# A change to a kernel

A Trainium2 kernel in Tile. Each change is traced through the code before it is run; then its result is given, and at the end why.

## The inputs

From the reference program:

~~~python
D_MODEL = 1024
BATCH = 1
SEQ = 1024
DEPTH = 2
CTX_LEN = 256
GRID_W = 64
MIX_WIDTH = D_MODEL
ATTN_HEADS = 4
ATTN_QK_DIM = 64
ATTN_V_DIM = 2 * ATTN_QK_DIM
Q_W = ATTN_HEADS * 2 * ATTN_QK_DIM
ATTN_WIDTH = ATTN_HEADS * ATTN_V_DIM
CONV_WIDTH = MIX_WIDTH - ATTN_WIDTH
CONV_GROUPS = 8
CONV_K = 3
K_OFF = Q_W
V_OFF = 2 * Q_W
B_OFF = V_OFF + ATTN_WIDTH
C_OFF = B_OFF + CONV_WIDTH
X_OFF = C_OFF + CONV_WIDTH
EVEN_IN = X_OFF + CONV_WIDTH
CHUNK = 128
CMLP_GROUPS = 4
CMLP_WIDTH = MIX_WIDTH
N_EXPERTS = 16
EXPERT_HIDDEN = D_MODEL
CAPACITY_FACTOR = 2
ROPE_THETA = 10000.0
NORM_EPS = 1e-6
Q_BLOCK = 128
N_EVEN = (DEPTH + 1) // 2
N_ODD = DEPTH // 2
kernel_name = "hybrid_diffattn_shortconv_chunkmlp_ecmoe_dit"
_first_inputs = setup_inputs
~~~

The reference program's inputs, by name, type and shape:

~~~text
x: float32 [1, 1024, 1024]
c: float32 [1, 1024]
ctx: float32 [1, 256, 1024]
c_ctx: float32 [1024]
w_mod: float32 [2, 1024, 6144]
b_mod: float32 [2, 6144]
norm1: float32 [2, 1024]
norm2: float32 [2, 1024]
even_w_in: float32 [1, 1024, 3072]
even_lambda: float32 [1, 4, 64]
even_subln: float32 [1, 128]
even_conv_w: float32 [1, 3, 512]
odd_w_in: float32 [1, 1024, 2048]
odd_v_norm: float32 [1, 1024]
odd_w_s: float32 [1, 4, 128, 128]
odd_b_s: float32 [1, 4, 128]
w_out: float32 [2, 1024, 1024]
w_router: float32 [2, 1024, 16]
w_gate: float32 [2, 16, 1024, 1024]
w_up: float32 [2, 16, 1024, 1024]
w_down: float32 [2, 16, 1024, 1024]
final_norm: float32 [1024]
~~~

## The kernel

This version passes the check below. Parts that the changes do not touch are left out, as marked.

~~~python
from contextlib import ExitStack
import concourse.bass as bass
import concourse.tile as tile
from concourse import mybir
F32 = mybir.dt.float32
F32R = mybir.dt.float32r
BF = mybir.dt.bfloat16
I32 = mybir.dt.int32
AF = mybir.ActivationFunctionType
OP = mybir.AluOpType
AX = mybir.AxisListType
PSUM = bass.MemoryType.PSUM
DRAM = bass.MemoryType.DRAM
P = 128
D = 1024
KC = 8
SEQ = 1024
NT = 8
CTX = 256
NCT = 2
HEADS = 4
NE = 16
CAP = 128
EPS = 1e-6
ARENA = 52 * 1024 - 64
SHAPES = {
    "sizes": (D, SEQ, CTX),
}
class Buf:
    def __init__(self, arena, off, words, ap):
        self.arena, self.off, self.words, self.ap = arena, off, words, ap
    def free(self):
        self.arena.release(self.off, self.words)
    def alias(self, shape, dt):
        return self.arena.view(self.off, shape, dt)
    def __getitem__(self, k):
        return self.ap[k]
class Arena:
    def __init__(self, nc, ctx, words):
        self.nc = nc
        self.base = (nc.sbuf_base + 63) // 64 * 64
        ctx.enter_context(nc.sbuf_tensor("arena", [P, words], F32))
        self.count = 0
        self.segs = [[0, words, 0]]
        self.clock = 0
        self.zone = {}
    def _find(self, words, lo, hi, at=False):
        grid = min(words & -words, 1024)
        best = None
        segs = [[max(s, lo), min(s + n, hi), t] for s, n, t in self.segs if s < hi and s + n > lo]
        for i, (first, last, _) in enumerate(segs):
            for start in range(lo if at else (first + grid - 1) // grid * grid, last, grid):
                stamp, end = 0, start
                for s, e, t in segs[i:]:
                    if (s != end and end != start) or end - start >= words:
                        break
                    stamp, end = max(stamp, t), e
                if end - start >= words and (best is None or (stamp, start) < best):
                    best = (stamp, start)
        return best
    @staticmethod
    def words(shape, dt):
        n = 1
        for s in shape:
            n *= s
        return n, ((n if dt != BF else (n + 1) // 2) + 15) // 16 * 16
    def room(self, shape, zone):
        return self._find(self.words(shape, F32)[1], *self.zone[zone]) is not None
    def alloc(self, shape, dt=F32, zone="work", at=None):
        n, words = self.words(shape, dt)
        if zone == "work" and words <= 64:
            zone = "tiny"
        if at is not None:
            best = self._find(words, at, at + words, True)
        else:
            best = self._find(words, *self.zone[zone])
        if best is None:
            raise RuntimeError(f"no room for {words} in {zone} {at} {self.zone.get(zone)}: {self.segs}")
        off = best[1]
        self._take(off, words)
        ap = self.view(off, shape, dt)
        return Buf(self, off, words, ap)
    def view(self, off, shape, dt):
        n, _ = self.words(shape, dt)
        self.count += 1
        t = self.nc.alloc_sbuf_tensor_at(f"buf{self.count}", [P, n], dt, offset=self.base + 4 * off)
        ap = t.ap()
        names = "abcd"[:len(shape)]
        if len(shape) > 1:
            ap = ap.rearrange(f"p ({' '.join(names)}) -> p {' '.join(names)}", **dict(zip(names, shape)))
        return ap
    def _take(self, off, words):
        out = []
        for s, n, t in self.segs:
            e = s + n
            if e <= off or s >= off + words:
                out.append([s, n, t])
                continue
            if s < off:
                out.append([s, off - s, t])
            if e > off + words:
                out.append([off + words, e - off - words, t])
        self.segs = out
    def release(self, off, words):
        self.clock += 1
        self.segs.append([off, words, self.clock])
        self.segs.sort()
class Net:
    def __init__(self, tc, ctx, a, out, manual=False):
# ... lines 110 to 112 left out
        ps = ctx.enter_context(tc.tile_pool(name="ps", bufs=1, space=PSUM))
        dr = ctx.enter_context(tc.tile_pool(name="dr", bufs=1, space=DRAM))
        self.A = Arena(self.nc, ctx, ARENA)
        self.PS = ps.tile([P, 8, 512], F32, name="psum")
        self.X = dr.tile([SEQ, D], F32, name="xbuf")
        self.H2 = dr.tile([SEQ, D], F32, name="h2buf")
        self.QD = dr.tile([NT, P, HEADS, 3, P], F32, name="qbuf")
        self.MD = dr.tile([NT, P, KC, 2, P], F32, name="mixbuf")
        self.MR = dr.tile([2, 4, D], F32, name="modrows")
        self.dbg = {}
    def bank(self, b, n=1):
        return self.PS[:, b:b + n, :].rearrange("p a b -> p (a b)")
    def split(self, hi, lo, src):
        self.nc.scalar.copy(hi, src)
        self.nc.vector.tensor_tensor(out=lo, in0=src, in1=hi.bitcast(F32), op=OP.subtract)
    def bcast_load(self, dst, src_row, n):
        self.nc.sync.dma_start(dst, bass.AP(tensor=src_row.tensor, offset=src_row.offset,
                                            ap=[[0, P], [1, n]]))
    def rsqrt(self, dst, ss, scale, n):
        nc, A = self.nc, self.A
        w = A.alloc([3, n])
        v, i, t = w[:, 0], w[:, 1], w[:, 2]
        nc.vector.tensor_scalar(v, ss, scale, EPS, op0=OP.mult, op1=OP.add)
        nc.vector.tensor_scalar(i.bitcast(I32), v.bitcast(I32), 1, None, op0=OP.logical_shift_right)
        nc.vector.tensor_scalar(dst.bitcast(I32), i.bitcast(I32), -1.0, float(0x5F3759DF),
                                op0=OP.mult, op1=OP.add)
        for _ in range(3):
            nc.vector.tensor_tensor(out=t, in0=dst, in1=dst, op=OP.mult)
            nc.vector.scalar_tensor_tensor(t, t, -0.5, v, op0=OP.mult, op1=OP.mult)
            nc.vector.scalar_tensor_tensor(dst, t, 1.5, dst, op0=OP.add, op1=OP.mult)
        w.free()
    def constants(self):
        nc, A, a = self.nc, self.A, self.a
        self.ident = A.alloc([P], zone="const")
        ij = A.alloc([P])
        nc.gpsimd.iota(ij.ap.bitcast(I32), pattern=[[1, P]], base=0, channel_multiplier=-1)
        nc.vector.tensor_scalar(self.ident.ap, ij.ap.bitcast(I32), 0.0, None, op0=OP.is_equal)
        self.before = A.alloc([P], BF, zone="const")
        nc.vector.tensor_scalar(self.before.ap, ij.ap.bitcast(I32), 0.0, None, op0=OP.is_gt)
        ij.free()
        self.ones = A.alloc([P], BF, zone="const")
        nc.vector.memset(self.ones.ap, 1.0)
        self.onec = A.alloc([1], zone="const")
        nc.vector.memset(self.onec.ap, 1.0)
        self.iota = A.alloc([P], zone="const")
        nc.gpsimd.iota(self.iota.ap, pattern=[[1, P]], base=0, channel_multiplier=0,
                       allow_small_or_imprecise_dtypes=True)
        self.part = A.alloc([1], zone="const")
        nc.gpsimd.iota(self.part.ap, pattern=[[0, 1]], base=0, channel_multiplier=1,
                       allow_small_or_imprecise_dtypes=True)
        rows = A.alloc([P])
        nc.vector.memset(rows.ap, 0.0)
        def put(r, n, ap):
            nc.sync.dma_start(rows[r:r + n, :], ap)
        put(0, 8, a["c"].rearrange("o (k p) -> (o k) p", p=P))
        put(8, 8, a["c_ctx"].rearrange("(k p) -> k p", p=P))
        put(16, 16, a["norm1"].rearrange("l (k p) -> (l k) p", p=P))
        put(32, 12, a["even_conv_w"].rearrange("o i (k p) -> (o i k) p", p=P))
        put(44, 1, a["even_subln"])
        for l in range(2):
            put(48 + 16 * l, 16, a["b_mod"][l, 0:2 * D].rearrange("(k p) -> k p", p=P))
        pt = self.bank(7)[:, :P]
        nc.tensor.transpose(pt, rows.ap, self.ident.ap)
        self.cols = A.alloc([P], zone="const")
        nc.scalar.copy(self.cols.ap, pt)
        rows.free()
        self.sc = A.alloc([2, KC], zone="const")
        nc.scalar.activation(self.sc.ap, self.cols[:, 0:16].rearrange("p (s k) -> p s k", s=2), AF.Silu)
        self.subln = A.alloc([1], zone="const")
        nc.vector.tensor_scalar(self.subln.ap, self.cols[:, 44:45], 1.0 - 0.2, None, op0=OP.mult)
        lam = A.alloc([4, 64])
        self.bcast_load(lam.ap, a["even_lambda"], 256)
        pr = A.alloc([2, 64])
        v = lam.ap.rearrange("p (a b) n -> p a b n", a=2)
        nc.vector.tensor_tensor(out=pr.ap, in0=v[:, :, 0], in1=v[:, :, 1], op=OP.mult)
        s2 = A.alloc([2])
        nc.vector.tensor_reduce(out=s2.ap, in_=pr.ap, axis=AX.X, op=OP.add)
        e2 = A.alloc([2])
        nc.scalar.activation(e2.ap, s2.ap, AF.Exp)
        self.neglam = A.alloc([1], zone="const")
        nc.vector.tensor_tensor(out=self.neglam.ap, in0=e2[:, 1:2], in1=e2[:, 0:1], op=OP.subtract)
        nc.vector.tensor_scalar(self.neglam.ap, self.neglam.ap, -0.2, None, op0=OP.add)
        for b in (lam, pr, s2, e2):
            b.free()
    def first_mods(self):
        nc, A, a = self.nc, self.A, self.a
        pm = self.bank(6)[:, :32].rearrange("p (n s) -> p n s", s=2)
        tiles = []
        for b in range(8):
            w = A.alloc([KC, 256], zone="big")
            nc.sync.dma_start(w.ap, a["w_mod"][0].rearrange("(k p) n -> p k n", p=P)[:, :, b * 256:(b + 1) * 256])
            tiles.append(w)
        for b in range(8):
            for j in range(2):
                for k in range(KC):
                    nc.tensor.matmul(pm[:, 2 * b + j, :], tiles[b][:, k, j * P:(j + 1) * P], self.sc[:, :, k],
                                     start=(k == 0), stop=(k == KC - 1))
            tiles[b].free()
        m = A.alloc([16, 2])
        nc.vector.tensor_tensor(out=m.ap, in0=pm, in1=self.cols[:, 48:64, None].to_broadcast([P, 16, 2]), op=OP.add)
        self.shift, self.scale = {}, {}
        for s in range(2):
            sh, sc = A.alloc([KC], zone="const"), A.alloc([KC], zone="const")
            nc.vector.tensor_copy(sh.ap, m[:, 0:8, s])
            nc.vector.scalar_tensor_tensor(sc.ap, m[:, 8:16, s], 1.0, self.cols[:, 16:24], op0=OP.add, op1=OP.mult)
            self.shift[0, s], self.scale[0, s] = sh, sc
        m.free()
    def late_mods(self):
        nc, A, a = self.nc, self.A, self.a
        passes = ((0, 2 * D), (0, 4 * D), (1, 0), (1, 2 * D), (1, 4 * D))
        steps = [(l, c0, k, c) for l, c0 in passes for k in range(KC) for c in (0, D)]
        tiles, accs = {}, {}
        def fetch(i):
            if i >= len(steps):
                return
            l, c0, k, c = steps[i]
            w = A.alloc([D])
            nc.sync.dma_start(w.ap, a["w_mod"][l, k * P:(k + 1) * P, c0 + c:c0 + c + D])
            tiles[i] = w
        for i in range(2):
            fetch(i)
        for i, (l, c0, k, c) in enumerate(steps):
            if k == 0 and c == 0:
                acc = A.alloc([2 * D])
                nc.vector.memset(acc.ap, 0.0)
                nc.sync.dma_start(acc[0:1, :], a["b_mod"][l:l + 1, c0:c0 + 2 * D])
            fetch(i + 2)
            w = tiles.pop(i)
            nc.vector.scalar_tensor_tensor(acc[:, c:c + D], w.ap, self.sc[:, 0, k:k + 1], acc[:, c:c + D],
                                           op0=OP.mult, op1=OP.add)
            w.free()
            yield
            if k < KC - 1 or c == 0:
                continue
            if c0:
                for j in range(4):
                    pr = self.bank(7)[0:1, :]
                    nc.tensor.matmul(pr, self.onec.ap, acc[:, j * 512:(j + 1) * 512], start=True, stop=True)
                    row = A.alloc([512])
                    cols = slice((j % 2) * 512, (j % 2 + 1) * 512)
                    if c0 == 4 * D and j < 2:
                        g = A.alloc([512])
                        nc.sync.dma_start(g[0:1, :], a["norm2"][l:l + 1, cols])
                        nc.vector.scalar_tensor_tensor(row[0:1, :], pr, 1.0, g[0:1, :], op0=OP.add, op1=OP.mult)
                        g.free()
                    else:
                        nc.scalar.copy(row[0:1, :], pr)
                    nc.gpsimd.dma_start(self.MR[l:l + 1, (c0 - 2 * D) // D + j // 2, cols], row[0:1, :])
                    row.free()
                    yield
            else:
                pc = self.bank(7)[:, :16]
                for j in range(16):
                    nc.tensor.matmul(pc[:, j:j + 1], acc[:, j * P:(j + 1) * P], self.onec.ap, start=True, stop=True)
                sh, sc = self.shift[1, 0], self.scale[1, 0]
                nc.vector.tensor_copy(sh.ap, pc[:, 0:8])
                nc.vector.scalar_tensor_tensor(sc.ap, pc[:, 8:16], 1.0, self.cols[:, 24:32], op0=OP.add, op1=OP.mult)
                yield
            acc.free()
    def xn_tile(self, src, dst, banks):
        nc, A = self.nc, self.A
        x = A.alloc([D])
        nc.sync.dma_start(x.ap, src)
        sq = A.alloc([D])
        st = A.alloc([2])
        nc.scalar.activation(sq.ap, x.ap, AF.Square, accum_out=st[:, 0:1])
        self.rsqrt(st[:, 1:2], st[:, 0:1], 1.0 / D, 1)
        nc.vector.tensor_scalar(sq.ap, x.ap, st[:, 1:2], None, op0=OP.mult)
        pt = self.bank(banks, 2).rearrange("p (k n) -> p k n", k=KC)
        for k in range(KC):
            nc.tensor.transpose(pt[:, k, :], sq[:, k * P:(k + 1) * P], self.ident.ap)
        nc.scalar.copy(dst, pt)
        for b in (x, sq, st):
            b.free()
    def modulate(self, hi, lo, xn, scale, shift, n):
        nc, A = self.nc, self.A
        for k in range(KC):
            t = A.alloc([n])
            nc.scalar.activation(hi[:, k], xn[:, k], AF.Identity, bias=shift[:, k:k + 1], scale=scale[:, k:k + 1])
            nc.vector.tensor_scalar(t.ap, xn[:, k], scale[:, k:k + 1], shift[:, k:k + 1], op0=OP.mult, op1=OP.add)
            nc.vector.tensor_tensor(out=lo[:, k], in0=t.ap, in1=hi[:, k].bitcast(F32), op=OP.subtract)
            t.free()
    def conv_weights(self, cc):
        nc, A, a = self.nc, self.A, self.a
        w = {}
        for name, off in (("c", 2048), ("x", 2560), ("b", 1536)):
            raw = A.alloc([KC, P], zone="big")
            nc.sync.dma_start(raw.ap, a["even_w_in"][0].rearrange("(k p) n -> p k n", p=P)
                              [:, :, off + cc * P:off + (cc + 1) * P])
            hi, lo = A.alloc([KC, P], F32R, zone="big"), A.alloc([KC, P], F32R, zone="big")
            self.split(hi.ap, lo.ap, raw.ap)
            raw.free()
            w[name] = (hi, lo)
        return w
    def fmm(self, out, w, hT, n0, n):
        nc = self.nc
        (wh, wl), (hh, hl) = w, hT
        for k in range(KC):
            r = slice(n0, n0 + n)
            nc.tensor.matmul(out, wl[:, k, :], hh[:, k, r], start=(k == 0), stop=False)
            nc.tensor.matmul(out, wh[:, k, :], hl[:, k, r], start=False, stop=False)
            nc.tensor.matmul(out, wh[:, k, :], hh[:, k, r], start=False, stop=(k == KC - 1))
    def conv(self, cc, w, step):
        nc, A = self.nc, self.A
        bk = {"c": 0, "x": 2, "b": 4}
        for name in ("c", "x", "b"):
            for blk in range(2):
                self.fmm(self.bank(bk[name] + blk), w[name], self.hT, blk * 512, 512)
                step()
        gc = A.alloc([SEQ])
        nc.scalar.copy(gc.ap, self.bank(0, 2))
        u = A.alloc([SEQ])
        nc.vector.tensor_tensor(out=u.ap, in0=self.bank(2, 2), in1=gc.ap, op=OP.mult)
        y = gc
        cw = [self.cols[:, 32 + 4 * i + cc:33 + 4 * i + cc] for i in range(3)]
        nc.vector.tensor_scalar(y.ap, u.ap, cw[1], None, op0=OP.mult)
        nc.vector.scalar_tensor_tensor(y[:, 1:], u[:, :-1], cw[0], y[:, 1:], op0=OP.mult, op1=OP.add)
        nc.vector.scalar_tensor_tensor(y[:, :-1], u[:, 1:], cw[2], y[:, :-1], op0=OP.mult, op1=OP.add)
        nc.vector.tensor_tensor(out=y.ap, in0=self.bank(4, 2), in1=y.ap, op=OP.mult)
        m = A.alloc([2, SEQ], F32R)
        self.split(m[:, 0], m[:, 1], y.ap)
        for i in range(2):
            nc.gpsimd.dma_start(self.MD[:, :, HEADS + cc, i, :].rearrange("t p n -> p t n"),
                                m[:, i].bitcast(F32).rearrange("p (t n) -> p t n", t=NT))
        for b in (gc, u, m):
            b.free()
        for hi, lo in w.values():
            hi.free()
            lo.free()
    def head_weights(self, off, zone="big"):
        nc, A, a = self.nc, self.A, self.a
        raw = A.alloc([KC, P], zone=zone)
        nc.sync.dma_start(raw.ap, a["even_w_in"][0].rearrange("(k p) n -> p k n", p=P)[:, :, off:off + P])
        hi, lo = A.alloc([KC, P], F32R, zone=zone), A.alloc([KC, P], F32R, zone=zone)
        self.split(hi.ap, lo.ap, raw.ap)
        raw.free()
        return hi, lo
    def rope(self, dst, src, blk, scale):
        nc, A = self.nc, self.A
        r = slice(blk * 512, (blk + 1) * 512)
        kf = A.alloc([512])
        rot = A.alloc([512])
        nc.scalar.activation(kf.ap, src, AF.Copy, scale=scale)
        nc.vector.stream_shuffle(rot.ap, kf.ap, [(i + 16) % 32 for i in range(32)])
        nc.vector.tensor_tensor(out=rot.ap, in0=rot.ap, in1=self.sin[:, r], op=OP.mult)
        nc.vector.tensor_tensor(out=kf.ap, in0=kf.ap, in1=self.cos[:, r], op=OP.mult)
        nc.vector.tensor_tensor(out=dst, in0=kf.ap, in1=rot.ap, op=OP.add)
        kf.free()
        rot.free()
    def q_pass(self, h, w, step):
        nc, A = self.nc, self.A
        for blk in range(2):
            b = self.bank(2 * (h % 2) + blk)
            self.fmm(b, w, self.hT, blk * 512, 512)
            q = A.alloc([512])
            self.rope(q.ap, b, blk, 0.125)
            o = A.alloc([4, 3, P], F32R)
            q4 = q.ap.rearrange("p (t n) -> p t n", t=4)
            for m in range(2):
                s, d = slice(64 * m, 64 * m + 64), slice(64 - 64 * m, 128 - 64 * m)
                nc.scalar.copy(o[s, :, m, :], q4[s])
                nc.scalar.copy(o[d, :, m, :], q4[s])
                nc.vector.tensor_tensor(out=o[s, :, 2, :], in0=q4[s], in1=o[s, :, m, :].bitcast(F32), op=OP.subtract)
            nc.gpsimd.dma_start(self.QD[blk * 4:blk * 4 + 4, :, h].rearrange("t p i n -> p t i n"), o.ap.bitcast(F32))
            q.free()
            o.free()
            step()
        for x in w:
            x.free()
    def v_pass(self, w):
        nc = self.nc
        wh, wl = w
        for t in range(NT + NCT):
            hh, hl = self.hT if t < NT else self.cT
            r = slice((t % NT) * P, (t % NT + 1) * P)
            b = self.bank(4 + t % 2)
            for k in range(KC):
                nc.tensor.matmul(b, hl[:, k, r], wh[:, k, :], start=(k == 0), stop=False)
                nc.tensor.matmul(b, hh[:, k, r], wl[:, k, :], start=False, stop=False)
                nc.tensor.matmul(b, hh[:, k, r], wh[:, k, :], start=False, stop=(k == KC - 1))
            self.split(self.V[:, 0, t, :], self.V[:, 1, t, :], b)
    def k_pass(self, h, w):
        nc, A = self.nc, self.A
        kr = A.alloc([SEQ + CTX])
        for blk in range(2):
            b = self.bank(2 * (h % 2) + blk)
            self.fmm(b, w, self.hT, blk * 512, 512)
            self.rope(kr[:, blk * 512:(blk + 1) * 512], b, blk, 1.0)
        b = self.bank(4 + h % 2)[:, :CTX]
        self.fmm(b, w, self.cT, 0, CTX)
        nc.scalar.copy(kr[:, SEQ:], b)
        for m in range(2):
            s, d = slice(64 * m, 64 * m + 64), slice(64 - 64 * m, 128 - 64 * m)
            kt = self.kT[:, h, m, :]
            nc.scalar.copy(kt[s], kr[s, :])
            nc.vector.tensor_tensor(out=kt[d], in0=kr[s, :], in1=kt[s].bitcast(F32), op=OP.subtract)
        kr.free()
        for x in w:
            x.free()
    def layer0_mix(self):
        nc, A, a = self.nc, self.A, self.a
        A.zone["big"], A.zone["work"] = (20480, 38400), (38400, 49152)
        hh, hl = A.alloc([KC, SEQ], F32R, at=0), A.alloc([KC, SEQ], F32R, at=8192)
        ch, cl = A.alloc([KC, CTX], F32R, at=16384), A.alloc([KC, CTX], F32R, at=18432)
        self.cos, self.sin = A.alloc([SEQ], at=49152), A.alloc([SEQ], at=50176)
        self.hT, self.cT = (hh, hl), (ch, cl)
        xn_t, xn_c = hl.alias([KC, SEQ], F32), cl.alias([KC, CTX], F32)
        def xn(t):
            self.xn_tile(a["x"][0, t * P:(t + 1) * P, :], xn_t[:, :, t * P:(t + 1) * P], 2 * (t % 2))
        for t in range(4):
            xn(t)
        self.first_mods()
        w = self.conv_weights(0)
        for t in range(4, 8):
            xn(t)
        self.shift[1, 0], self.scale[1, 0] = A.alloc([KC], zone="const"), A.alloc([KC], zone="const")
        for b in range(2):
            r = slice(b * 512, (b + 1) * 512)
            self.modulate(hh[:, :, r], hl[:, :, r], xn_t[:, :, r], self.scale[0, 0], self.shift[0, 0], 512)
        nc.sync.dma_start(self.cos.ap, a["rope_cos"])
        nc.sync.dma_start(self.sin.ap, a["rope_sin"])
        mods = self.late_mods()
        def step(n):
            for _ in range(n):
                next(mods, None)
        for cc in range(4):
            wn = self.conv_weights(cc + 1) if cc < 3 else None
            self.conv(cc, w, lambda: step(3))
            w = wn
        self.V = A.alloc([2, NT + NCT, 512], F32R, at=20480)
        A.zone["big"] = (30720, 38400)
        qw = [self.head_weights(0)]
        for h in range(HEADS):
            if h < 3:
                qw.append(self.head_weights((h + 1) * P))
            self.q_pass(h, qw[h], lambda: step(3))
        for _ in mods:
            pass
        for t in range(NCT):
            self.xn_tile(a["ctx"][0, t * P:(t + 1) * P, :], xn_c[:, :, t * P:(t + 1) * P], 6)
        self.modulate(ch.ap, cl.ap, xn_c, self.scale[0, 1], self.shift[0, 1], CTX)
        A.zone["big"], A.zone["work"], A.zone["raw"] = (30720, 38912), (46080, 49152), (38912, 40960)
        vw = self.convert_block(*self.load_block(a["even_w_in"][0], 1024, 4))
        A.zone["big"] = (40960, 46080)
        kw = [self.head_weights(512)]
        self.v_pass(vw)
        for x in vw:
            x.free()
        self.kT = A.alloc([HEADS, 2, SEQ + CTX], F32R, at=30720)
        for h in range(HEADS):
            if h < 3:
                kw.append(self.head_weights(512 + (h + 1) * P))
            self.k_pass(h, kw[h])
        for b in (hh, hl, ch, cl, self.cos, self.sin):
            b.free()
    def load_block(self, src, c0, nraw, zone="raw"):
        kk = KC // nraw
        raws = []
        def load(i):
            raw = self.A.alloc([kk, 512], zone=zone)
            self.nc.sync.dma_start(raw.ap, src.rearrange("(k p) n -> p k n", p=P)[:, i * kk:(i + 1) * kk, c0:c0 + 512])
            raws.append(raw)
        return load, raws, nraw
    def convert_block(self, load, raws, nraw):
        A = self.A
        hi, lo = A.alloc([KC, 512], F32R, zone="big"), A.alloc([KC, 512], F32R, zone="big")
        kk = KC // nraw
        for i in range(nraw):
            while len(raws) <= i:
                load(len(raws))
            self.split(hi[:, i * kk:(i + 1) * kk], lo[:, i * kk:(i + 1) * kk], raws[i].ap)
            raws[i].free()
        return hi, lo
    def attention(self):
        nc, A, a = self.nc, self.A, self.a
        NK = SEQ + CTX
        A.zone["work"], A.zone["raw"] = (0, 20480), (40960, 49152)
        blocks = [self.load_block(a["w_out"][0], 512 * n, 2) for n in range(2)]
        for load, _, n in blocks:
            for i in range(n):
                load(i)
        KB = ((0, 512), (512, 512), (1024, 256))
        units = [(t, h) for t in range(NT) for h in range(HEADS)]
        qts, st, osb = {}, {}, {}
        def load_q(t):
            q = A.alloc([HEADS, 3, P], F32R)
            nc.sync.dma_start(q.ap.bitcast(F32), self.QD[t])
            qts[t] = q
        def scores(u):
# ... lines 502 to 510 left out
            for m in range(2):
                S = self.bank(3 * m, 3)
                s = slice(64 * m, 64 * m + 64)
                for c0, n in KB:
                    nc.tensor.matmul(S[:, c0:c0 + n], q[:, h, m, :], self.kT[:, h, m, c0:c0 + n],
                                     start=True, stop=False)
                    nc.tensor.matmul(S[:, c0:c0 + n], q[s, h, 2, :], self.kT[s, h, m, c0:c0 + n],
                                     start=False, stop=True)
            for m in range(2):
                S = self.bank(3 * m, 3)[:, :NK]
                nc.vector.tensor_reduce(out=sm[:, 0, m:m + 1], in_=S, axis=AX.X, op=OP.max, negate=True)
                nc.scalar.activation(p[:, m], S, AF.Exp, bias=sm[:, 0, m:m + 1], accum_out=sm[:, 1, m:m + 1])
            nc.vector.reciprocal(sm[:, 2, :], sm[:, 1, :])
            nc.vector.tensor_copy(st[t][:, 0, h:h + 1], sm[:, 2, 0:1])
            nc.vector.tensor_scalar(sm[:, 3, 0:1], sm[:, 1, 0:1], sm[:, 2, 1:2], self.neglam.ap,
                                    op0=OP.mult, op1=OP.mult)
            nc.vector.scalar_tensor_tensor(p[:, 0], p[:, 1], sm[:, 3, 0:1], p[:, 0], op0=OP.mult, op1=OP.add)
            sm.free()
            return p
        def values(u, p):
            t, h = units[u]
            aT = A.alloc([2, 10, P], F32R)
            for g, n in ((0, 4), (4, 4), (8, 2)):
                b = self.bank(6 + (g // 4) % 2).rearrange("p (j n) -> p j n", n=P)[:, :n, :]
                for j in range(n):
                    nc.tensor.transpose(b[:, j, :], p[:, 0, (g + j) * P:(g + j + 1) * P], self.ident.ap)
                self.split(aT[:, 0, g:g + n], aT[:, 1, g:g + n], b)
            p.free()
            o = self.bank(7)[:, :P]
            for j in range(10):
                r = slice(h * P, (h + 1) * P)
                nc.tensor.matmul(o, aT[:, 1, j], self.V[:, 0, j, r], start=(j == 0), stop=False)
                nc.tensor.matmul(o, aT[:, 0, j], self.V[:, 1, j, r], start=False, stop=False)
                nc.tensor.matmul(o, aT[:, 0, j], self.V[:, 0, j, r], start=False, stop=(j == 9))
            aT.free()
            nc.scalar.copy(osb[t][:, h, :], o)
            sq = A.alloc([P])
            nc.scalar.activation(sq.ap, o, AF.Square, accum_out=st[t][:, 1, h:h + 1])
            sq.free()
            if h == HEADS - 1:
                finish(t)
        def finish(t):
            s, o = st[t], osb[t]
# ... lines 554 to 560 left out
            for h in range(HEADS):
                nc.tensor.transpose(b[:, h, :], o[:, h, :], self.ident.ap)
            y = A.alloc([HEADS, P])
            nc.vector.tensor_scalar(y.ap, b, self.subln.ap, None, op0=OP.mult)
            m = A.alloc([HEADS, 2, P], F32R)
            self.split(m[:, :, 0, :], m[:, :, 1, :], y.ap)
            nc.gpsimd.dma_start(self.MD[t, :, 0:HEADS], m.ap.bitcast(F32))
            for x in (y, m, s, o, qts[t]):
# ... lines 569 to 583 left out
        nc, A, a = self.nc, self.A, self.a
# ... lines 585 to 591 left out
        def router(t, h2):
            pt = self.bank(4, 2).rearrange("p (k n) -> p k n", k=KC)
            for k in range(KC):
                nc.tensor.transpose(pt[:, k, :], h2[:, k * P:(k + 1) * P], self.ident.ap)
            hT = A.alloc([KC, P])
            nc.scalar.copy(hT.ap, pt)
            for k in range(KC):
                nc.tensor.matmul(pl[:, t, :], hT[:, k, :], wr[:, k, :], start=(k == 0), stop=(k == KC - 1))
            nc.scalar.copy(self.probs[:, t, :], pl[:, t, :])
            hT.free()
            h2.free()
# ... lines 603 to 640 left out
        nc, A = self.nc, self.A
# ... lines 642 to 661 left out
        nc, A = self.nc, self.A
# ... lines 663 to 687 left out
        sh = A.alloc([P])
# ... lines 689 to 706 left out
        acc = A.alloc([2, NT + 1, NE], BF)
# ... lines 708 to 710 left out
        pc = self.bank(7)[:, :256].rearrange("p (i n) -> p i n", i=2)
# ... lines 712 to 746 left out
        nc, A, a = self.nc, self.A, self.a
# ... lines 748 to 756 left out
        def pump():
            while stream and A.room([2, D], "ring"):
                e, m, i = stream.pop(0)
                raw = A.alloc([2, D], zone="ring")
                nc.sync.dma_start(raw.ap, a[m][l, e, i * 256:(i + 1) * 256, :].rearrange("(j p) n -> p j n", p=P))
                raws[e, m, i] = raw
        self.pump = pump
    def moe(self, l):
        nc, A, a = self.nc, self.A, self.a
# ... lines 766 to 768 left out
        G, XT, H = {}, {}, {}
# ... lines 770 to 788 left out
        def to_cols(src):
            hi, lo = A.alloc([KC, P], F32R), A.alloc([KC, P], F32R)
            for g in range(2):
                b = self.bank(6 + g).rearrange("p (j n) -> p j n", n=P)
                for j in range(4):
                    k = 4 * g + j
                    nc.tensor.transpose(b[:, j, :], src[:, k * P:(k + 1) * P], self.ident.ap)
                self.split(hi[:, 4 * g:4 * g + 4], lo[:, 4 * g:4 * g + 4], b)
            return hi, lo
# ... lines 798 to 816 left out
        def gate(e, mid=None):
            product(e, "w_gate", XT[e], 4, mid)
            s = A.alloc([D])
            nc.scalar.activation(s.ap, self.bank(4, 2), AF.Silu)
            H[e] = s
        def up(e, mid=None):
            product(e, "w_up", XT[e], 2, mid)
            s = H[e]
            nc.vector.scalar_tensor_tensor(s.ap, s.ap, G[e][1].ap, self.bank(2, 2), op0=OP.mult, op1=OP.mult)
            for b in XT.pop(e):
                b.free()
        def turn(e):
            s = H[e]
            H[e] = to_cols(s.ap)
            s.free()
        def down(e):
            product(e, "w_down", H[e], 0)
            for b in H.pop(e):
                b.free()
            xg, val, idx = G.pop(e)
            y = A.alloc([D])
            nc.vector.tensor_tensor(out=y.ap, in0=self.bank(0, 2), in1=g2.ap, op=OP.mult)
            nc.gpsimd.indirect_dma_start(out=self.X,
                                         out_offset=bass.IndirectOffsetOnAxis(ap=idx.ap.bitcast(I32)[:, :1], axis=0),
                                         in_=y.ap, in_offset=None, compute_op=OP.add)
            for b in (y, val, idx):
                b.free()
        def cols(e):
            XT[e] = to_cols(G[e][0].ap)
            G[e][0].free()
        def ahead(e):
            def f():
                if e < NE:
                    cols(e)
                if e + 1 < NE:
                    prep(e + 1)
            return f
# ... lines 854 to 859 left out
            def nxt(e=e):
                if e + 2 < NE:
                    prep(e + 2)
                if e + 1 < NE:
                    cols(e + 1)
# ... lines 865 to 872 left out
    def layer1_mix(self):
        nc, A, a = self.nc, self.A, self.a
        hh, hl = A.alloc([KC, SEQ], F32R, at=0), A.alloc([KC, SEQ], F32R, at=8192)
        A.zone["big"], A.zone["work"], A.zone["raw"] = (16384, 32768), (43008, 51200), (40960, 43008)
        def block(src, c0):
            return self.convert_block(*self.load_block(src, c0, 4))
        xn_t = hl.alias([KC, SEQ], F32)
# ... lines 880 to 887 left out
        vn = A.alloc([D])
# ... lines 889 to 893 left out
        wsT = A.alloc([2, 4, P], F32R)
# ... lines 895 to 898 left out
        bsT = A.alloc([4])
# ... lines 900 to 903 left out
        V = A.alloc([NT, D], at=32768)
        def tok(t, w, b):
            wh, wl = w
            r = slice(t * P, (t + 1) * P)
            for k in range(KC):
                nc.tensor.matmul(b, hl[:, k, r], wh[:, k, :], start=(k == 0), stop=False)
                nc.tensor.matmul(b, hh[:, k, r], wl[:, k, :], start=False, stop=False)
                nc.tensor.matmul(b, hh[:, k, r], wh[:, k, :], start=False, stop=(k == KC - 1))
        def spatial(t, vh, vl):
            o = self.bank(4, 2)
            for g in range(4):
                r = slice(g * 256, (g + 1) * 256)
                nc.tensor.matmul(o[:, r], wsT[:, 1, g], vh[:, r], start=True, stop=False)
                nc.tensor.matmul(o[:, r], wsT[:, 0, g], vl[:, r], start=False, stop=False)
                nc.tensor.matmul(o[:, r], wsT[:, 0, g], vh[:, r], start=False, stop=True)
                nc.scalar.activation(V[:, t, r], o[:, r], AF.Identity, bias=bsT[:, g:g + 1])
            vh.free()
            vl.free()
        n = 0
        prev = None
        for half in range(2):
            wn = block(win, D + 512) if half == 0 else block(win, 0)
            for t in range(NT):
# ... lines 927 to 931 left out
                if half == 1:
                    if prev is not None:
                        spatial(*prev)
                    sq, st = A.alloc([D]), A.alloc([2])
                    nc.scalar.activation(sq.ap, V[:, t], AF.Square, accum_out=st[:, 0:1])
                    self.rsqrt(st[:, 1:2], st[:, 0:1], 1.0 / D, 1)
                    nc.vector.scalar_tensor_tensor(sq.ap, V[:, t], st[:, 1:2], vn.ap, op0=OP.mult, op1=OP.mult)
                    vh, vl = A.alloc([D], F32R), A.alloc([D], F32R)
                    self.split(vh.ap, vl.ap, sq.ap)
                    sq.free()
                    st.free()
# ... lines 943 to 948 left out
        def turn(t):
            b = self.bank(4, 2).rearrange("p (k n) -> p k n", k=KC)
            for k in range(KC):
                nc.tensor.transpose(b[:, k, :], V[:, t, k * P:(k + 1) * P], self.ident.ap)
            r = slice(t * P, (t + 1) * P)
            self.split(hh[:, :, r], hl[:, :, r], b)
        prev2 = None
        for half in range(2):
            if half == 0:
                wn = block(win, 512)
                spatial(*prev)
            else:
                wo.append(block(a["w_out"][1], 0))
            for t in range(NT):
                b = self.bank(n % 4)
                n += 1
                tok(t, w, b)
                r = slice(half * 512, (half + 1) * 512)
                u = A.alloc([512])
                nc.scalar.activation(u.ap, b, AF.Gelu)
                nc.vector.tensor_tensor(out=V[:, t, r], in0=V[:, t, r], in1=u.ap, op=OP.mult)
                u.free()
                if half == 1:
                    if prev2 is not None:
                        turn(prev2)
                    prev2 = t
            for x in w:
                x.free()
            w = wn
        turn(prev2)
        V.free()
        wo.append(block(a["w_out"][1], 512))
        for x in (vn, wsT, bsT):
            x.free()
        return hh, hl, wo
    def final(self):
        nc, A, a = self.nc, self.A, self.a
        fn = A.alloc([D])
        self.bcast_load(fn.ap, a["final_norm"], D)
        for t in range(NT):
            x = A.alloc([D])
            nc.sync.dma_start(x.ap, self.X[t * P:(t + 1) * P, :])
            sq, st = A.alloc([D]), A.alloc([2])
            nc.scalar.activation(sq.ap, x.ap, AF.Square, accum_out=st[:, 0:1])
            self.rsqrt(st[:, 1:2], st[:, 0:1], 1.0 / D, 1)
            nc.vector.scalar_tensor_tensor(x.ap, x.ap, st[:, 1:2], fn.ap, op0=OP.mult, op1=OP.mult)
            nc.sync.dma_start(self.out[0, t * P:(t + 1) * P, :], x.ap)
            for b in (x, sq, st):
                b.free()
        fn.free()
    def run(self):
        nc, A, a = self.nc, self.A, self.a
        A.zone.update(const=(51200, 52736), tiny=(52736, ARENA), work=(38400, 49152))
        self.constants()
        self.layer0_mix()
        w = self.attention()
        def mix0(t):
            m = A.alloc([KC, 2, P], F32R)
            nc.sync.dma_start(m.ap.bitcast(F32), self.MD[t])
            return m[:, :, 0], m[:, :, 1], m.free
        self.start_stream(0)
        self.project(0, mix0, lambda t: a["x"][0, t * P:(t + 1) * P, :], w)
        self.route()
        A.zone["work"], A.zone["big"], A.zone["ring"] = (36864, 51200), (20480, 36864), (0, 20480)
        self.moe(0)
        hh, hl, w = self.layer1_mix()
        def mix1(t):
            r = slice(t * P, (t + 1) * P)
            return hh[:, :, r], hl[:, :, r], lambda: None
# ... lines 1018 to 1026 left out
_INS = ["x", "c", "ctx", "c_ctx", "w_mod", "b_mod", "norm1", "norm2", "even_w_in", "even_lambda", "even_subln",
        "even_conv_w", "odd_w_in", "odd_v_norm", "odd_w_s", "odd_b_s", "w_out", "w_router", "w_gate", "w_up",
        "w_down", "final_norm"]
def _rope_tables():
    import numpy as np
    inv = np.float32(1.0) / (np.float32(10000.0) ** (np.arange(0, 32, 2, dtype=np.float32) / np.float32(32)))
    pos = np.arange(SEQ)
    ang_r = (pos // 64).astype(np.float32)[:, None] * inv
    ang_c = (pos % 64).astype(np.float32)[:, None] * inv
    ang = np.concatenate([ang_r, ang_r, ang_c, ang_c], axis=-1)
    sign = np.where((np.arange(64) % 32) < 16, -1.0, 1.0).astype(np.float32)
    cos = np.cos(ang.astype(np.float64)).astype(np.float32)
    sin = np.sin(ang.astype(np.float64)).astype(np.float32) * sign
    two = lambda z: np.ascontiguousarray(np.concatenate([z, z], axis=1).T)
    return two(cos), two(sin)
def kernel(**inputs):
# ... lines 1043 to 1050 left out
    for name, v in arrays.items():
        args[name] = nc.dram_tensor(f"in_{name}_dram", v.shape, mybir.dt.from_np(v.dtype), kind="ExternalInput").ap()
        feed[f"in_{name}_dram"] = v
    out = nc.dram_tensor("out_0_dram", (1, SEQ, D), F32, kind="ExternalOutput").ap()
# ... lines 1055 to 1060 left out
~~~

## The check

Each version is built for the chip and then run in the instruction-level simulator with its race detector on. The run must end, and the outputs must be finite and agree with the reference within bounds. A version can fail by a data race, a semaphore race, a deadlock, NaN or inf, wrong values, a read of memory that it has not written, or a refusal by the build. The simulator fills memory that was never written with NaN and refuses most reads of bytes that still belong to an earlier tile. Tile gives a tile its slot at its first write; tiles of one tag take their slots in the order in which the code first writes them, while other ready work may be reordered; a deadlock over slots is found when the kernel is built.

## Change 1, to the kernel above

~~~diff
--- before.py
+++ after.py
@@ -44,7 +44,7 @@
         self.segs = [[0, words, 0]]
         self.clock = 0
         self.zone = {}
-    def _find(self, words, lo, hi, at=False):
+    def _find(self, words, lo, hi, at=False, pack=False):
         grid = min(words & -words, 1024)
         best = None
         segs = [[max(s, lo), min(s + n, hi), t] for s, n, t in self.segs if s < hi and s + n > lo]
@@ -55,8 +55,9 @@
                     if (s != end and end != start) or end - start >= words:
                         break
                     stamp, end = max(stamp, t), e
-                if end - start >= words and (best is None or (stamp, start) < best):
-                    best = (stamp, start)
+                key = (0 if pack else stamp, start)
+                if end - start >= words and (best is None or key < best):
+                    best = key
         return best
     @staticmethod
     def words(shape, dt):
@@ -66,14 +67,14 @@
         return n, ((n if dt != BF else (n + 1) // 2) + 15) // 16 * 16
     def room(self, shape, zone):
         return self._find(self.words(shape, F32)[1], *self.zone[zone]) is not None
-    def alloc(self, shape, dt=F32, zone="work", at=None):
+    def alloc(self, shape, dt=F32, zone="work", at=None, pack=False):
         n, words = self.words(shape, dt)
         if zone == "work" and words <= 64:
             zone = "tiny"
         if at is not None:
             best = self._find(words, at, at + words, True)
         else:
-            best = self._find(words, *self.zone[zone])
+            best = self._find(words, *self.zone[zone], pack=pack or zone in ("raw", "rows"))
         if best is None:
             raise RuntimeError(f"no room for {words} in {zone} {at} {self.zone.get(zone)}: {self.segs}")
         off = best[1]
@@ -130,16 +131,24 @@
                                             ap=[[0, P], [1, n]]))
     def rsqrt(self, dst, ss, scale, n):
         nc, A = self.nc, self.A
-        w = A.alloc([3, n])
-        v, i, t = w[:, 0], w[:, 1], w[:, 2]
-        nc.vector.tensor_scalar(v, ss, scale, EPS, op0=OP.mult, op1=OP.add)
+        if n == 1:
+            w = A.alloc([3])
+            v, i, t = w[:, 0:1], w[:, 1:2], w[:, 2:3]
+            nc.vector.tensor_scalar(v, ss, 0.5 * scale, 0.5 * EPS, op0=OP.mult, op1=OP.add)
+        else:
+            w = A.alloc([3, n])
+            v, i, t = w[:, 0], w[:, 1], w[:, 2]
+            nc.vector.tensor_scalar(v, ss, 0.5 * scale, 0.5 * EPS, op0=OP.mult, op1=OP.add)
         nc.vector.tensor_scalar(i.bitcast(I32), v.bitcast(I32), 1, None, op0=OP.logical_shift_right)
-        nc.vector.tensor_scalar(dst.bitcast(I32), i.bitcast(I32), -1.0, float(0x5F3759DF),
+        nc.vector.tensor_scalar(dst.bitcast(I32), i.bitcast(I32), -1.0, float(0x5F3759DF - 0x400000),
                                 op0=OP.mult, op1=OP.add)
         for _ in range(3):
-            nc.vector.tensor_tensor(out=t, in0=dst, in1=dst, op=OP.mult)
-            nc.vector.scalar_tensor_tensor(t, t, -0.5, v, op0=OP.mult, op1=OP.mult)
-            nc.vector.scalar_tensor_tensor(dst, t, 1.5, dst, op0=OP.add, op1=OP.mult)
+            if n == 1:
+                nc.vector.scalar_tensor_tensor(t, dst, v, dst, op0=OP.mult, op1=OP.mult)
+            else:
+                nc.vector.tensor_tensor(out=t, in0=dst, in1=dst, op=OP.mult)
+                nc.vector.tensor_tensor(out=t, in0=t, in1=v, op=OP.mult)
+            nc.vector.scalar_tensor_tensor(dst, t, 1.5, dst, op0=OP.subtract, op1=OP.mult, reverse0=True)
         w.free()
     def constants(self):
         nc, A, a = self.nc, self.A, self.a
@@ -196,30 +205,46 @@
             b.free()
     def first_mods(self):
         nc, A, a = self.nc, self.A, self.a
-        pm = self.bank(6)[:, :32].rearrange("p (n s) -> p n s", s=2)
-        tiles = []
-        for b in range(8):
-            w = A.alloc([KC, 256], zone="big")
-            nc.sync.dma_start(w.ap, a["w_mod"][0].rearrange("(k p) n -> p k n", p=P)[:, :, b * 256:(b + 1) * 256])
-            tiles.append(w)
-        for b in range(8):
-            for j in range(2):
-                for k in range(KC):
-                    nc.tensor.matmul(pm[:, 2 * b + j, :], tiles[b][:, k, j * P:(j + 1) * P], self.sc[:, :, k],
-                                     start=(k == 0), stop=(k == KC - 1))
-            tiles[b].free()
-        m = A.alloc([16, 2])
-        nc.vector.tensor_tensor(out=m.ap, in0=pm, in1=self.cols[:, 48:64, None].to_broadcast([P, 16, 2]), op=OP.add)
+        acc = A.alloc([2 * D])
+        rows = self.PS[0:1, 4:8, :]
+        for k in range(KC):
+            w = A.alloc([2 * D], zone="big")
+            nc.sync.dma_start(w.ap, a["w_mod"][0, k * P:(k + 1) * P, 0:2 * D])
+            if k == 0:
+                nc.vector.tensor_scalar(acc.ap, w.ap, self.sc[:, 0, k:k + 1], None, op0=OP.mult)
+            else:
+                nc.vector.scalar_tensor_tensor(acc.ap, w.ap, self.sc[:, 0, k:k + 1], acc.ap, op0=OP.mult, op1=OP.add)
+            for j in range(4):
+                nc.tensor.matmul(rows[:, j, :], self.sc[:, 1, k:k + 1], w[:, j * 512:(j + 1) * 512],
+                                 start=(k == 0), stop=(k == KC - 1))
+            w.free()
         self.shift, self.scale = {}, {}
-        for s in range(2):
-            sh, sc = A.alloc([KC], zone="const"), A.alloc([KC], zone="const")
-            nc.vector.tensor_copy(sh.ap, m[:, 0:8, s])
-            nc.vector.scalar_tensor_tensor(sc.ap, m[:, 8:16, s], 1.0, self.cols[:, 16:24], op0=OP.add, op1=OP.mult)
-            self.shift[0, s], self.scale[0, s] = sh, sc
+        self.feature_cols(0, 0, acc)
+        row = A.alloc([2 * D])
+        nc.scalar.copy(row[0:1, :], rows)
+        pc = self.bank(3)[:, :16]
+        for j in range(16):
+            nc.tensor.transpose(pc[:, j:j + 1], row[0:1, j * P:(j + 1) * P], self.ident[0:1, 0:1])
+        row.free()
+        self.finish_cols(0, 1, pc)
+    def feature_cols(self, l, s, acc, bank=2):
+        pc = self.bank(bank)[:, :16]
+        for j in range(16):
+            self.nc.tensor.matmul(pc[:, j:j + 1], acc[:, j * P:(j + 1) * P], self.onec.ap, start=True, stop=True)
+        acc.free()
+        self.finish_cols(l, s, pc)
+    def finish_cols(self, l, s, pc):
+        nc, A = self.nc, self.A
+        m = A.alloc([16])
+        nc.vector.tensor_tensor(out=m.ap, in0=pc, in1=self.cols[:, 48 + 16 * l:64 + 16 * l], op=OP.add)
+        sh, sc = A.alloc([KC], zone="const"), A.alloc([KC], zone="const")
+        nc.vector.tensor_copy(sh.ap, m[:, 0:8])
+        nc.vector.scalar_tensor_tensor(sc.ap, m[:, 8:16], 1.0, self.cols[:, 16 + 8 * l:24 + 8 * l],
+                                       op0=OP.add, op1=OP.mult)
+        self.shift[l, s], self.scale[l, s] = sh, sc
         m.free()
-    def late_mods(self):
-        nc, A, a = self.nc, self.A, self.a
-        passes = ((0, 2 * D), (0, 4 * D), (1, 0), (1, 2 * D), (1, 4 * D))
+    def late_mods(self, passes):
+        nc, A, a = self.nc, self.A, self.a
         steps = [(l, c0, k, c) for l, c0 in passes for k in range(KC) for c in (0, D)]
         tiles, accs = {}, {}
         def fetch(i):
@@ -234,12 +259,16 @@
         for i, (l, c0, k, c) in enumerate(steps):
             if k == 0 and c == 0:
                 acc = A.alloc([2 * D])
-                nc.vector.memset(acc.ap, 0.0)
-                nc.sync.dma_start(acc[0:1, :], a["b_mod"][l:l + 1, c0:c0 + 2 * D])
+                if c0:
+                    nc.vector.memset(acc.ap, 0.0)
+                    nc.sync.dma_start(acc[0:1, :], a["b_mod"][l:l + 1, c0:c0 + 2 * D])
             fetch(i + 2)
             w = tiles.pop(i)
-            nc.vector.scalar_tensor_tensor(acc[:, c:c + D], w.ap, self.sc[:, 0, k:k + 1], acc[:, c:c + D],
-                                           op0=OP.mult, op1=OP.add)
+            if c0 == 0 and k == 0:
+                nc.vector.tensor_scalar(acc[:, c:c + D], w.ap, self.sc[:, 0, k:k + 1], None, op0=OP.mult)
+            else:
+                nc.vector.scalar_tensor_tensor(acc[:, c:c + D], w.ap, self.sc[:, 0, k:k + 1], acc[:, c:c + D],
+                                               op0=OP.mult, op1=OP.add)
             w.free()
             yield
             if k < KC - 1 or c == 0:
@@ -260,15 +289,10 @@
                     nc.gpsimd.dma_start(self.MR[l:l + 1, (c0 - 2 * D) // D + j // 2, cols], row[0:1, :])
                     row.free()
                     yield
+                acc.free()
             else:
-                pc = self.bank(7)[:, :16]
-                for j in range(16):
-                    nc.tensor.matmul(pc[:, j:j + 1], acc[:, j * P:(j + 1) * P], self.onec.ap, start=True, stop=True)
-                sh, sc = self.shift[1, 0], self.scale[1, 0]
-                nc.vector.tensor_copy(sh.ap, pc[:, 0:8])
-                nc.vector.scalar_tensor_tensor(sc.ap, pc[:, 8:16], 1.0, self.cols[:, 24:32], op0=OP.add, op1=OP.mult)
+                self.feature_cols(l, 0, acc, 7)
                 yield
-            acc.free()
     def xn_tile(self, src, dst, banks):
         nc, A = self.nc, self.A
         x = A.alloc([D])
@@ -390,7 +414,7 @@
                 nc.tensor.matmul(b, hl[:, k, r], wh[:, k, :], start=(k == 0), stop=False)
                 nc.tensor.matmul(b, hh[:, k, r], wl[:, k, :], start=False, stop=False)
                 nc.tensor.matmul(b, hh[:, k, r], wh[:, k, :], start=False, stop=(k == KC - 1))
-            self.split(self.V[:, 0, t, :], self.V[:, 1, t, :], b)
+            nc.scalar.copy(self.V[:, t, :], b)
     def k_pass(self, h, w):
         nc, A = self.nc, self.A
         kr = A.alloc([SEQ + CTX])
@@ -418,34 +442,33 @@
         self.hT, self.cT = (hh, hl), (ch, cl)
         xn_t, xn_c = hl.alias([KC, SEQ], F32), cl.alias([KC, CTX], F32)
         def xn(t):
-            self.xn_tile(a["x"][0, t * P:(t + 1) * P, :], xn_t[:, :, t * P:(t + 1) * P], 2 * (t % 2))
+            self.xn_tile(a["x"][0, t * P:(t + 1) * P, :], xn_t[:, :, t * P:(t + 1) * P], 0)
+        self.first_mods()
         for t in range(4):
             xn(t)
-        self.first_mods()
         w = self.conv_weights(0)
         for t in range(4, 8):
             xn(t)
-        self.shift[1, 0], self.scale[1, 0] = A.alloc([KC], zone="const"), A.alloc([KC], zone="const")
         for b in range(2):
             r = slice(b * 512, (b + 1) * 512)
             self.modulate(hh[:, :, r], hl[:, :, r], xn_t[:, :, r], self.scale[0, 0], self.shift[0, 0], 512)
         nc.sync.dma_start(self.cos.ap, a["rope_cos"])
         nc.sync.dma_start(self.sin.ap, a["rope_sin"])
-        mods = self.late_mods()
+        mods = self.late_mods(((0, 2 * D), (0, 4 * D), (1, 0)))
         def step(n):
             for _ in range(n):
                 next(mods, None)
         for cc in range(4):
             wn = self.conv_weights(cc + 1) if cc < 3 else None
-            self.conv(cc, w, lambda: step(3))
+            self.conv(cc, w, lambda: step(2))
             w = wn
-        self.V = A.alloc([2, NT + NCT, 512], F32R, at=20480)
+        self.V = A.alloc([NT + NCT, 512], at=20480)
         A.zone["big"] = (30720, 38400)
         qw = [self.head_weights(0)]
         for h in range(HEADS):
             if h < 3:
                 qw.append(self.head_weights((h + 1) * P))
-            self.q_pass(h, qw[h], lambda: step(3))
+            self.q_pass(h, qw[h], lambda: step(1))
         for _ in mods:
             pass
         for t in range(NCT):
@@ -475,7 +498,7 @@
         return load, raws, nraw
     def convert_block(self, load, raws, nraw):
         A = self.A
-        hi, lo = A.alloc([KC, 512], F32R, zone="big"), A.alloc([KC, 512], F32R, zone="big")
+        hi, lo = (A.alloc([KC, 512], F32R, zone="big", pack=True) for _ in range(2))
         kk = KC // nraw
         for i in range(nraw):
             while len(raws) <= i:
@@ -529,19 +552,17 @@
             return p
         def values(u, p):
             t, h = units[u]
-            aT = A.alloc([2, 10, P], F32R)
+            aT = A.alloc([10, P])
             for g, n in ((0, 4), (4, 4), (8, 2)):
                 b = self.bank(6 + (g // 4) % 2).rearrange("p (j n) -> p j n", n=P)[:, :n, :]
                 for j in range(n):
                     nc.tensor.transpose(b[:, j, :], p[:, 0, (g + j) * P:(g + j + 1) * P], self.ident.ap)
-                self.split(aT[:, 0, g:g + n], aT[:, 1, g:g + n], b)
+                nc.scalar.copy(aT[:, g:g + n], b)
             p.free()
             o = self.bank(7)[:, :P]
             for j in range(10):
                 r = slice(h * P, (h + 1) * P)
-                nc.tensor.matmul(o, aT[:, 1, j], self.V[:, 0, j, r], start=(j == 0), stop=False)
-                nc.tensor.matmul(o, aT[:, 0, j], self.V[:, 1, j, r], start=False, stop=False)
-                nc.tensor.matmul(o, aT[:, 0, j], self.V[:, 0, j, r], start=False, stop=(j == 9))
+                nc.tensor.matmul(o, aT[:, j], self.V[:, j, r], start=(j == 0), stop=(j == 9))
             aT.free()
             nc.scalar.copy(osb[t][:, h, :], o)
             sq = A.alloc([P])
~~~

### Trace

1. The diff, in order.
 - `_find`/`alloc`: new `pack`, where the key becomes `(0, start)`. Zones "raw" and "rows" always pack.
 - `rsqrt`: v is halved, the magic is lowered by 0x400000, Newton uses `reverse0=True`, and n == 1 has its own branch.
 - `first_mods`: `acc` in work, `w` [2048] in big, rows in PSUM banks 4-7, partition 0, columns in banks 2 and 3.
 - `feature_cols` and `finish_cols`: new helpers.
 - `late_mods`: takes `passes`; the c0 == 0 case starts by a multiply; the `acc.free()` calls move.
 - `v_pass`: V is [10, 512] F32, written by one copy.
 - `layer0_mix`: `first_mods` comes first, `xn` uses banks 0-1, `late_mods` gets three passes, steps drop to 2 and 1, V shrinks.
 - `convert_block`: packed hi/lo.
 - `values`: aT is [10, P] F32, with one matmul per j.

2. Does `pack` break the search? `best = key` keeps `start` in index 1, and `alloc` reads `best[1]`. `room` only tests for None. For the v weights, raw is (38912, 40960) with 1024-word pieces. Piece 0 takes 38912 and is freed after its split, piece 1 takes 38912 again. That costs overlap only. The big zone (30720, 38912) holds 8192 words: hi at 30720, lo at 34816, ending at 38912. In `attention`, raw (40960, 49152) takes four 2048-word pieces at 40960, 43008, 45056 and 47104, ending exactly at 49152. kT ends at 30720 + 10240 = 40960. All of it fits. The unpacking of the two-item generator is legal.

3. Is the new `rsqrt` the same function? With v = x/2 the exponent falls by one, so bits(v) = bits(x) - 0x800000 and i falls by 0x400000. The lowered magic gives the same start value. Then t = y*v*y = 0.5*x*y², and reversed subtract gives (1.5 - t)*y. The old form was (1.5 - 0.5*x*y²)*y. They are equal. For n == 1, `w = A.alloc([3])` gives [P, 3] and the slices are [P, 1]. For other n the square is written to t before it is multiplied by v. Values agree. Whether the builder takes `reverse0` there is not printed.

4. `first_mods`, k = 0: `w` [P, 2048] is loaded, acc = w * sc[:, 0, 0:1], four matmuls with K=128, M=1, N=512 go to banks 4, 5, 6, 7 with start=True. k = 3: acc accumulates, matmuls add with start=False. k = 7: stop=True. Each open group has its own bank, so no group's start clears another's bits; the Trainium skill's PSUM page limits that clearing to one bank by the written quadrants. Big is 17920 words and w takes 2048 with a free at the end of each trip, so space is ample.

5. Do the columns come out right? `feature_cols` computes pc[n, j] = sum over p of acc[p, 128j + n] in bank 2, one complete matmul per column, so repeated starts lose nothing. `finish_cols` adds cols 48:64 for l=0 and 64:80 for l=1, which are where `put(48 + 16 * l, ...)` placed b_mod. norm1 is cols 16:24 and 24:32. `self.shift, self.scale = {}, {}` precedes both uses. Const gets the same six 16-word buffers as before.

6. The context row: `nc.scalar.copy(row[0:1, :], rows)` has an output of [1, 2048] and an input of [1, 4, 512]. Element counts are 2048 on both sides and the order matches. ScalarE may read PSUM. Whether the builder insists on equal ranks is unknown from the printed lines, so this stays a small residual. The transposes take [1, 128] with a 1x1 identity equal to 1.0 and write [128, 1] in bank 3. Only partition 0 of `row` is written and only partition 0 is read.

7. `late_mods`, inside one pass. For (1, 0), i = 32 writes acc[:, 0:1024] by multiply and i = 33 (k == 0, c = D) writes acc[:, 1024:2048]; k = 1 onward accumulates. No unwritten half is read, and the bias now comes from cols. For c0 != 0 the memset and the bias row remain. Each branch frees acc once. `feature_cols(l, 0, acc, 7)` creates `self.shift[1, 0]`, formerly allocated before; the leftover loop `for _ in mods: pass` finishes it before layer 1 needs it. Bank 7 is not used by conv or q_pass.

8. `late_mods`, across passes. The old tuple was `((0, 2 * D), (0, 4 * D), (1, 0), (1, 2 * D), (1, 4 * D))`. The only call now is `self.late_mods(((0, 2 * D), (0, 4 * D), (1, 0)))`. Who writes `self.MR[1]`? The one writer is `self.MR[l:l + 1, (c0 - 2 * D) // D + j // 2, cols]`, reached only for c0 != 0.
 - (0, 2D), j = 0..3: MR[0, 0] and MR[0, 1].
 - (0, 4D), j = 0..3: MR[0, 2] and MR[0, 3].
 - (1, 0): the else branch, no MR write.
 - (1, 2D) and (1, 4D): absent.
 So MR[1, 0..3], 4 x 1024 floats, have no writer.

9. Could a second call fill them? The diff has no hunk in `route`, `moe`, `layer1_mix` or `run`. An unchanged hidden call would have had to fit the old signature with no arguments, and under the new required `passes` it would raise. So no hidden line supplies the layer-1 rows through this generator.

10. Are they read? `MR` is a DRAM tile of [2, 4, D] holding gate, shift, norm2-scaled scale and gate for each layer. The readers lie in left-out lines, so the exact line cannot be quoted. `moe(l)` uses `g2.ap` in `down`, and it takes l; the second layer's mixer feeds `mix1` into the shared machinery. Layer 1 has no other source for its mixer gate, its MoE modulation and g2, since cols hold only b_mod[l, 0:2D]. The passing version was correct because those two passes filled the rows. The layer-1 read therefore takes bytes never written.

11. Remaining places. V is 5120 words at 20480, ending at 25600, clear of big at 30720. aT F32 against V F32 is a matched fp32 pair, and with full fp32 operands the hi/lo terms are not needed. The transpose copies out of banks 6 and 7 precede `o` in bank 7 by tracked dependencies. aT shrinks from 2560 to 1280 words. Xn tiles sharing banks 0-1 are serialised by Tile.

12. Weighing. The arithmetic, allocation and bank changes close. The fault met on every schedule is that MR[1] keeps no writer while layer 1 needs it. The rows hold the NaN fill, so the forecast is a read of never-written memory. NaN in an output is the same fault under another name and comes second. A build refusal over the rank mismatch in step 6 or over `reverse0` is a lesser possibility.

Verdict before the run: it reads memory that it has not written, or goes out of bounds (chance of passing: 4 in 100).

### Result

The version produced NaN or inf.

~~~text
NonfiniteError: modrows_65 has 131072 nan elements, 100%
~~~

## Trying a fix

Step 8 found this fault. The 131072 NaN elements of modrows_65 match one 1024-float row of MR, named "modrows", read for 128 partitions: likely a layer-1 row. The call in layer0_mix must again supply passes (1, 2 * D) and (1, 4 * D).

~~~diff
--- before.py
+++ after.py
@@ -455,5 +455,5 @@
         nc.sync.dma_start(self.cos.ap, a["rope_cos"])
         nc.sync.dma_start(self.sin.ap, a["rope_sin"])
-        mods = self.late_mods(((0, 2 * D), (0, 4 * D), (1, 0)))
+        mods = self.late_mods(((0, 2 * D), (0, 4 * D), (1, 0), (1, 2 * D), (1, 4 * D)))
         def step(n):
             for _ in range(n):
~~~

All eight rows of MR get a writer again. The generator now has 97 yields; the steps take 48 in conv and 8 in q_pass, and the existing drain loop takes the other 41 before the work zone shrinks. Up to the convolutions' end allocations are unchanged; in the drain acc, tiles, row and g fit in 10752 words. A second fault behind the NaN, such as a value error in layer 1, is the remaining risk. Chance of passing: 88 in 100.

The patched version passed the check.

The patched version passed the check and was not run on a chip. The longer tuple restores the rows that had no writer, so the patch cures the fault. It gives up the part of the change that took these two passes out of `layer0_mix`: 41 yields now go to the drain loop before the context tiles. A second `late_mods` call in `layer1_mix`, before the rows are read, might serve as well if the zones there have room. The try guessed at the left-out reading line.

## Why change 1 failed

The rule that decides this comes from the check's own statement: memory never written holds NaN. A row of `MR` is valid only if some pass with c0 != 0 wrote it for that layer. Before the change, the five-pass tuple inside `late_mods` protected every row.

A chip would be harmed too: the code leaves layer 1 with whatever bytes the DRAM tile held.

The trace in hindsight. Step 8 decided the case by listing the MR writes per pass.

Step 12 is false in ranking: it forecast "a read of never-written memory" first, with NaN "comes second". The run reported NaN.

Step 10 rested on left-out reader lines. The message confirms that a tensor named after `modrows` is NaN but does not print the reading line. Step 9's argument from the signature stands.

The patched version keeps the `reverse0` subtract and the row copy of unequal ranks, so the doubts in steps 3, 6 and 12 close for the build and simulator. No second fault showed.

To carry over. When a change shortens the list of passes given to a generator that fills a buffer, list each slice every remaining pass writes, and confirm that each slice read later still has a writer.
